# A change to a kernel

A Trainium2 kernel in Tile. Each change is traced through the code before it is run; then its result is given, and at the end why.

## The inputs

From the reference program:

~~~python
D_MODEL = 1024
BATCH = 1
SEQ = 1024
DEPTH = 1
MIX_WIDTH = D_MODEL
RWKV_WIDTH = MIX_WIDTH // 2
RWKV_HEAD = 64
RWKV_HEADS = RWKV_WIDTH // RWKV_HEAD
DECAY_LORA = 64
ICLR_LORA = 64
VMIX_LORA = 32
MLA_WIDTH = MIX_WIDTH - RWKV_WIDTH
MLA_V_HEAD = 64
MLA_HEADS = MLA_WIDTH // MLA_V_HEAD
MLA_NOPE = 64
MLA_ROPE = 32
Q_LORA = 384
KV_LORA = 256
ROPE_THETA = 10000.0
Q_BLOCK = 128
NORM_EPS = 1e-6
GN_EPS = 64e-5
SHIFT_WIDTH = 3 * RWKV_WIDTH + DECAY_LORA + ICLR_LORA
O_GR = SHIFT_WIDTH
O_CQ = O_GR + RWKV_WIDTH
O_CKV = O_CQ + Q_LORA
O_KR = O_CKV + KV_LORA
O_GM = O_KR + MLA_ROPE
IN_WIDTH = O_GM + MLA_WIDTH
kernel_name = 'hymba_rwkv7_mla_adaln_block'
_first_inputs = setup_inputs
~~~

The reference program's inputs, by name, type and shape:

~~~text
x: float32 [1, 1024, 1024]
c: float32 [1, 1024]
positions: int32 [1, 1024]
norm_g: float32 [1, 1024]
w_ada: float32 [1, 1024, 3072]
b_ada: float32 [1, 3072]
w_in: float32 [1, 1024, 3360]
w_vmix_down: float32 [0, 1024, 32]
mu_shift: float32 [1, 1664]
mu_vmix: float32 [0, 32]
w0: float32 [1, 512]
w_decay_up: float32 [1, 64, 512]
a0: float32 [1, 512]
w_iclr_up: float32 [1, 64, 512]
v0: float32 [0, 512]
w_vmix_up: float32 [0, 32, 512]
k_k: float32 [1, 512]
k_a: float32 [1, 512]
r_k: float32 [1, 8, 64]
lnx_w: float32 [1, 512]
lnx_b: float32 [1, 512]
q_norm_g: float32 [1, 384]
kv_norm_g: float32 [1, 256]
w_uq: float32 [1, 384, 768]
w_ukv: float32 [1, 256, 1024]
w_out: float32 [1, 1024, 1024]
final_g: float32 [1024]
~~~

## The kernel

This version passes the check below. Parts that the changes do not touch are left out, as marked.

~~~python
import math
from contextlib import ExitStack, contextmanager
import numpy as np
import concourse.bass as bass
import concourse.tile as tile
from concourse import mybir
from concourse._compat import with_exitstack
F32 = mybir.dt.float32
F32R = mybir.dt.float32r
BF16 = mybir.dt.bfloat16
I32 = mybir.dt.int32
AF = mybir.ActivationFunctionType
ALU = mybir.AluOpType
AX = mybir.AxisListType
PSUM = bass.MemoryType.PSUM
DRAM = bass.MemoryType.DRAM
P = 128
S = 1024
D = 1024
NK = D // P
HALF = 512
H = 8
NP = 4
RW = 512
C = 64
NC_ = S // C
O_LORA = 1536
O_GR = 1664
O_CQ = 2176
O_CKV = 2560
O_KR = 2816
O_GM = 2848
EPS = 1e-6
# ... lines 34 to 41 stand in the diff
ORDER = tuple((s, i) for s in range(2) for i in range(8))
EARLY = 58
# ... lines 44 to 57 stand in the diff
         ("inv", 1), ("sgn", 1), ("hs_a", 1), ("hs_b", 1), ("ones", 1), ("pw", 1)]
_COL = {}
for _n, _k in _COLS:
    _COL[_n] = sum(k for _, k in _COLS[: len(_COL)])
NCOL = sum(k for _, k in _COLS)
_CST = [("ident", 128), ("blk", 128), ("cum", 128), ("m_a", 128), ("m_b", 128), ("caus", 128)]
_CS = {}
for _n, _k in _CST:
    _CS[_n] = (sum(k for _, k in _CST[: len(_CS)]), _k)
NCST = sum(k for _, k in _CST)
@with_exitstack
def hymba_kernel(ctx: ExitStack, tc: tile.TileContext, x, pos, cols, cst, winit, w_ada, b_gate, w_in, w_lora, w0,
                 w_uqn, w_uqr, w_k, w_v, w_out, final_g, out, dbg=None):
    nc = tc.nc
    V, A, G, T, SY = nc.vector, nc.scalar, nc.gpsimd, nc.tensor, nc.sync
    def tap(name, ap):
        if dbg is not None and name in dbg:
            SY.dma_start(dbg[name], ap)
    def pool(stack, name, bufs=1, **kw):
        if kw.get("space") is not DRAM:
            kw["reuse_waits"] = "tile"
        return stack.enter_context(tc.tile_pool(name=name, bufs=bufs, **kw))
    const = pool(ctx, "const")
    dram = pool(ctx, "dram", space=DRAM)
# ... lines 82 to 84 left out
    def col(name, i=0):
        return colt[:, _COL[name] + i: _COL[name] + i + 1]
    def cs(name):
        a, n = _CS[name]
        return cstt[:, a: a + n]
    ident = cs("ident")
    identb = const.tile([P, P], BF16, name="identb")
    causb = const.tile([P, P], BF16, name="causb")
    rs = [const.tile([P, 8], F32, name=f"rs{i}") for i in range(2)]
    d_cos = dram.tile([P, S], F32, name="d_cos")
# ... lines 95 to 100 stand in the diff
    d_c = [dram.tile([P, S], F32, name=f"d_c{p}") for p in range(5)]
    d_kr = dram.tile([2, 32, S], F32, name="d_kr")
    d_n = [dram.tile([32, 32, 32], F32, name=f"d_n{i}") for i in range(8)]
    d_w = [dram.tile([32, 32, 32], F32, name=f"d_w{i}") for i in range(8)]
    d_qr = dram.tile([2, H, 32, S], F32, name="d_qr")
    held = ExitStack()
    ch = pool(held, "ch", side="right")
# ... lines 108 to 110 left out
    hTh = [hpool.tile([P, S], F32R, name=f"hTh{k}") for k in range(NK)]
    hTl = [hpool.tile([P, S], F32R, name=f"hTl{k}") for k in range(NK)]
    w_in_r = w_in.rearrange("(k p) n -> p k n", p=P)
    def load_w(c0, m, dst=wpool, nb=4, src=wpool, nr=WRAW):
        parts = []
        for q in range(2):
            ks = slice(q * 4, q * 4 + 4)
            raw = src.tile([P, 4, P], F32, tag="wraw", name="wraw", bufs=nr)
            hi = dst.tile([P, 4, P], F32R, tag="whi", name="whi", bufs=nb - 1)
            lo = dst.tile([P, 4, P], F32R, tag="wlo", name="wlo", bufs=nb - 1)
            SY.dma_start(raw[:, :, :m], w_in_r[:, ks, c0:c0 + m])
            A.copy(hi[:, :, :m], raw[:, :, :m])
            G.tensor_tensor(lo[:, :, :m], raw[:, :, :m], hi[:, :, :m].bitcast(F32), ALU.subtract)
            parts.append((hi, lo))
        return parts
    def mm3(ps, m, w, hsl, k, first, last):
        hi, lo = w[k // 4]
        a, b = hTh[k][:, hsl], hTl[k][:, hsl]
        T.matmul(ps[:m], lhsT=hi[:, k % 4, :m], rhs=a, start=first, stop=False)
        T.matmul(ps[:m], lhsT=hi[:, k % 4, :m], rhs=b, start=False, stop=False)
        T.matmul(ps[:m], lhsT=lo[:, k % 4, :m], rhs=a, start=False, stop=last)
# ... lines 132 to 136 left out
    psA = pool(banks_a, "psA", 2, space=PSUM)
    left = ExitStack()
    lwp = pool(left, "lwp")
    LW = lwp.tile([P, S], F32, name="LW")
    hpi = lwp.tile([P, 1], F32, name="hpi")
    V.memset(hpi[:], math.pi / 2)
    a0h = lwp.tile([P, 4], F32, name="a0h")
    V.tensor_scalar(a0h[:], colt[:, _COL["a0"]:_COL["a0"] + 4], 0.5, None, ALU.mult)
    kah = lwp.tile([P, 4], F32, name="kah")
    V.tensor_scalar(kah[:], colt[:, _COL["k_a"]:_COL["k_a"] + 4], 0.5, None, ALU.mult)
    kam = lwp.tile([P, 4], F32, name="kam")
    V.tensor_scalar(kam[:], kah[:], -1.0, 1.0, ALU.mult, ALU.add)
    omu = lwp.tile([P, 13], F32, name="omu")
    V.tensor_scalar(omu[:], colt[:, _COL["mu"]:_COL["mu"] + 13], -1.0, 1.0, ALU.mult, ALU.add)
# ... lines 151 to 157 stand in the diff
        def g(*a):
            with tc.high_priority(offset=EVAC):
                f(*a)
        return g
    def evac_shift(ti, dest):
# ... lines 163 to 174 stand in the diff
                cy = evp.tile([P, 1], F32, tag="cy", name="cy", bufs=4)
                V.tensor_scalar(cy[:], ps[:, HALF - 1:HALF], col("mu", ti), None, ALU.mult)
# ... lines 177 to 184 stand in the diff
    def evac_gate(dst):
        @first
        def f(h, ps):
            tg = etile("tg")
            A.activation(tg[:], ps[:], AF.Tanh, scale=0.5)
            V.scalar_tensor_tensor(tg[:], tg[:], 1.0, ps[:], ALU.add, ALU.mult)
            SY.dma_start(dst[:, h * HALF:(h + 1) * HALF], tg[:])
        return f
    cc = colt[:, _COL["c"]:_COL["c"] + 8]
    csil = const.tile([P, 8], F32, name="csil")
    A.activation(csil[:], cc, AF.Tanh, scale=0.5)
# ... lines 196 to 202 stand in the diff
              for i, t in enumerate(("rq", "rq", "rq", "KB", "KB", "ST", "ST", "N"))]
        bs1 = st.tile([P, 8], F32, name="bs1")
        V.tensor_scalar(bs1[:], colt[:, _COL["b_scale"]:_COL["b_scale"] + 8], 1.0, None, ALU.add)
        def load_ada(kt):
            parts = []
            for q in range(4):
                t = ch.tile([P, 2, 2, P], F32, tag="GA", name="wa", bufs=CB["GA"])
# ... lines 210 to 213 left out
        def load_x(i):
            SY.dma_start(xt[i][:], x[i * P:(i + 1) * P, :])
            ss = st.tile([P, 1], F32, tag="ss", name="ss", bufs=8)
            A.activation(hTl[i][:], xt[i][:], AF.Square, accum_out=ss[:])
            V.tensor_scalar(ss[:], ss[:], 1.0 / D, EPS, ALU.mult, ALU.add)
            G.tensor_tensor(ss[:], ss[:], col("pw"), ALU.pow)
            V.tensor_scalar(xt[i][:], xt[i][:], ss[:], None, ALU.mult)
        def modulation(kt):
            w = wa.pop(kt)
            ma = st.tile([P, 2, P], F32, tag="ma", name="ma", bufs=2)
            V.tensor_scalar(ma[:], w[0], csil[:, 0:1], None, ALU.mult)
            for e in range(1, 8):
                V.scalar_tensor_tensor(ma[:], w[e], csil[:, e:e + 1], ma[:], ALU.mult, ALU.add)
            mp = psA.tile([P, 2], F32, tag="rp", name="mp")
            for g in range(2):
                T.matmul(mp[:, g:g + 1], lhsT=ma[:, g, :], rhs=col("ones"), start=True, stop=True)
            sc = st.tile([P, 2], F32, tag="sc", name="sc", bufs=3)
            V.tensor_scalar(sc[:, 0:1], mp[:, 0:1], col("b_shift", kt), None, ALU.add)
            V.tensor_scalar(sc[:, 1:2], mp[:, 1:2], bs1[:, kt:kt + 1], col("norm_g", kt), ALU.add, ALU.mult)
            scs[kt] = sc
        def turn_x(kt, h):
            hs = slice(h * HALF, (h + 1) * HALF)
            sc = scs[kt]
            tp = psA.tile([P, HALF], F32, tag="rp", name="tp")
            for j in range(4):
                T.transpose(tp[:, j * P:(j + 1) * P], xt[h * 4 + j][:, kt * P:(kt + 1) * P], ident)
            hf = st.tile([P, HALF], F32, tag="hf", name="hf", bufs=2)
            A.activation(hf[:], tp[:], AF.Identity, scale=sc[:, 1:2], bias=sc[:, 0:1])
            A.copy(hTh[kt][:, hs], hf[:])
# ... lines 243 to 251 left out
        V.tensor_copy(identb[:], ident)
        V.tensor_copy(causb[:], cs("caus"))
        ws = [load_w(GROUP[0][0], P)]
        ws.append(load_w(GROUP[1][0], P, src=st))
        for i in range(4, 8):
            load_x(i)
        ws.append(load_w(GROUP[2][0], P, st, 3, st))
        acc = [[(psM if m == 0 else psA).tile([P, HALF], F32, tag=t, name=f"acc{m}{h}", bufs=1 if m == 1 else 2)
                for h, t in enumerate(tags)] for m, tags in enumerate((("mm", "mm"), ("rc", "ry"), ("rt", "rt")))]
# ... lines 261 to 263 left out
        for i, (kt, h) in enumerate(seq):
# ... lines 265 to 271 left out
            for m in range(3):
                mm3(acc[m][h], P, ws[m], slice(h * HALF, (h + 1) * HALF), kt, kt == 0, kt == NK - 1)
        for m in range(3):
            for h in range(2):
                GROUP[m][1](h, acc[m][h])
    for k in range(NK):
        tap(f"hT{k}", hTh[k][:].bitcast(F32))
    tap("LW", LW[:])
    def proj(c0, m, evac):
        def steps(w):
            for h in range(2):
                ps = psM.tile([P, HALF], F32, tag="mm", name="mm")
                for k in range(NK):
                    mm3(ps, m, w, slice(h * HALF, (h + 1) * HALF), k, k == 0, k == NK - 1)
                    if k == NK - 1:
                        evac(h, ps)
                    yield
# ... lines 289 to 295 stand in the diff
                cr = etile("craw")
                A.copy(cr[:], ps[:])
                SY.dma_start(d_c[base + i][:, h * HALF:(h + 1) * HALF], cr[:])
                sq = etile("csq")
                A.activation(sq[:], ps[:], AF.Square)
                sp = psM.tile([P, 4], F32, tag="mm", name="lps")
                for j in range(4):
                    T.matmul(sp[:, j:j + 1], lhsT=sq[:, j * P:(j + 1) * P], rhs=col("ones"), start=True, stop=True)
                r = rs[which][:, h * 4:h * 4 + 4]
                if i == 0:
                    V.tensor_copy(r, sp[:])
                else:
                    V.tensor_tensor(r, r, sp[:], ALU.add)
                if i == n - 1:
                    V.tensor_scalar(r, r, 1.0 / (n * P), EPS, ALU.mult, ALU.add)
                    G.tensor_tensor(r, r, col("pw").to_broadcast([P, 4]), ALU.pow)
            return f
        return [proj(c0 + i * P, P, ev(i)) for i in range(n)]
    def scale_ckv():
        for h in range(2):
            hs = slice(h * HALF, (h + 1) * HALF)
            dg = etile("dg")
            for i in range(4):
                js = slice(i * P, (i + 1) * P)
                A.activation(dg[:, js], ident, AF.Copy, scale=rs[1][:, h * 4 + i:h * 4 + i + 1])
# ... lines 321 to 323 left out
            for i in range(4):
                js = slice(i * P, (i + 1) * P)
                T.matmul(ps[:, js], lhsT=col("ones").to_broadcast([P, P]), rhs=dg[:, js], start=True, stop=True)
            for i in (3, 4):
                t = etile("cr")
# ... lines 329 to 332 left out
    def tables():
        lim = 3.1415925
        for h in range(2):
            hs = slice(h * HALF, (h + 1) * HALF)
            pi_ = etile("pi_")
            SY.dma_start(pi_[:].bitcast(I32), pos[:, hs].to_broadcast([P, HALF]))
            ang = etile("ang")
            V.tensor_copy(ang[:], pi_[:].bitcast(I32))
            V.tensor_scalar(ang[:], ang[:], col("inv"), None, ALU.mult)
            yield
            nn = etile("nn")
            V.tensor_scalar(nn[:], ang[:], 1.0 / (2 * math.pi), 12582912.0, ALU.mult, ALU.add)
            V.tensor_scalar(nn[:], nn[:], 12582912.0, None, ALU.subtract)
            for part in (6.25, 0.033203125, 2 * math.pi - 6.25 - 0.033203125):
                V.scalar_tensor_tensor(ang[:], nn[:], -part, ang[:], ALU.mult, ALU.add)
# ... lines 348 to 350 left out
            A.activation(nn[:], nn[:], AF.Sin, scale=-1.0, bias=hpi[:])
            A.activation(ang[:], ang[:], AF.Sin, scale=col("sgn"))
# ... lines 353 to 355 left out
    def rotate(x, n, hs, dst, tile=None, tabs=None):
        swap = [(i + 16) % 32 for i in range(32)]
        tile = tile or (lambda nm, dt=F32: evp.tile([P, HALF], dt, tag="e2", name=nm, bufs=3))
# ... lines 359 to 361 left out
        for i, (t, d) in enumerate(((x, d_cos), (y, d_sin))):
            if tabs is None:
# ... lines 364 to 368 left out
        V.tensor_tensor(x, x, y, ALU.add)
        hi = tile("rh", F32R)[0:n]
        lo = tile("rl", F32R)[0:n]
        A.copy(hi, x)
        V.tensor_tensor(lo, x, hi.bitcast(F32), ALU.subtract)
        SY.dma_start(dst[0], hi.bitcast(F32))
        SY.dma_start(dst[1], lo.bitcast(F32))
    def krope():
        def ev(h, ps):
            hs = slice(h * HALF, (h + 1) * HALF)
            kr = etile("kraw")
            A.copy(kr[0:32], ps[0:32])
            rotate(kr, 32, hs, [d_kr[j, :, hs] for j in range(2)])
        return proj(O_KR, 32, ev)
    tm = pool(left, "tm")
    kbp = pool(top, "kbp", side="right")
    TTs = [ch.tile([P, 8, C], F32, name=f"TT{i}") for i in range(2)]
    for t in TTs:
        for a in (32, 96):
            G.memset(t[a:a + 32, :, 0:32], 0.0)
    def t2(nm, shape=(P, 8, C)):
# ... lines 390 to 417 stand in the diff
        ps = psA.tile([P, HALF], F32, tag="rp", name="nps")
        for i in range(4):
            T.matmul(ps[:, 2 * i:2 * i + 2], lhsT=sq[:, i * P:(i + 1) * P], rhs=cs("blk")[:, ::64],
                     start=True, stop=True)
        rn = tm.tile([P, 8], F32, tag="rn", name="rn", bufs=2)
        V.tensor_scalar(rn[:], ps[:, 0:8], 1e-24, None, ALU.max)
        G.tensor_tensor(rn[:], rn[:], col("pw").to_broadcast([P, 8]), ALU.pow)
# ... lines 425 to 431 stand in the diff
        for i in range(4):
            T.matmul(flat(ps)[:, i * P:(i + 1) * P], lhsT=z[:, i, :], rhs=cs("cum"), start=True, stop=True)
        E = tm.tile([P, 8, C + 1], F32, tag="E", name="E")
        G.memset(E[:, :, 0:1], 1.0)
        A.activation(E[:, :, 1:], ps[:], AF.Exp, scale=-KAPPA)
        Ei = t2("Ei")
        A.activation(Ei[:], ps[:], AF.Exp, scale=KAPPA)
# ... lines 439 to 472 stand in the diff
            for s in range(2):
# ... lines 474 to 480 stand in the diff
            un["GA"][s][q] = ga
            V.tensor_tensor(ga[:], pp[s][:], mk[:, None, :].to_broadcast([P, 4, P]), ALU.mult)
            for b in range(2):
                rr = slice(s * 64 + b * 32, s * 64 + b * 32 + 32)
                SY.dma_start(dn[s, q, b], ga[rr, :, b * 32:b * 32 + 32])
    def alloc_b(un):
        un["KB"] = ch.tile([P, 2, 8, C], F32, tag="KB", name="KB", bufs=CB["KB"])
        un["ST"] = ch.tile([P, 8, 2, C], F32, tag="ST", name="ST", bufs=CB["ST"])
    def turn_kb(un):
        ps = [psA.tile([P, 8, C], F32, tag="rt", name="tps") for _ in range(2)]
        for c in range(8):
            for s in range(2):
                rows = slice(s * 64, s * 64 + 64)
                T.transpose(ps[s][:, c, :], un["kb"][rows, c, :, :].rearrange("p a t -> p (a t)"), ident[rows, rows])
        for s in range(2):
            A.activation(un["KB"][:, s], ps[s][:], AF.Copy, scale=col("hs_b" if s else "hs_a"))
    def turn_v(un, q):
        qs = slice(q * 4, q * 4 + 4)
        ps = psA.tile([64, 4, P], F32, tag="rt", name="vps")
        for i in range(4):
            c = q * 4 + i
            T.transpose(ps[:, i, :], un["v"][:, c * C:(c + 1) * C], ident)
# ... lines 503 to 509 stand in the diff
        W = ch.tile([P, 8, 32], F32, tag="W", name="W")
        SY.dma_start(W[:].rearrange("p i t -> p (i t)"), winit)
        tp = ch.tile([P, 128], F32, tag="wtmp", name="wtmp")
        for u in range(31):
            n, m = u // 4 + 1, 31 - u
            t = tp[:, :n * m].rearrange("p (i t) -> p i t", i=n)
            V.tensor_tensor(t, W[:, 0:n, u:u + 1].to_broadcast([P, n, m]),
                            N[:, u:u + 1, u + 1:32].to_broadcast([P, n, m]), ALU.mult)
            V.tensor_tensor(W[:, 0:n, u + 1:32], W[:, 0:n, u + 1:32], t, ALU.subtract)
        d = d_w[i][:].rearrange("n (i q) t -> q n i t", q=4)
# ... lines 520 to 527 stand in the diff
        for s in range(2):
            a = s * 64
            SY.dma_start(W1[a:a + 32], dw[s, 0])
            SY.dma_start(TT[a + 32:a + 64, :, 32:64], dw[s, 1])
            SY.dma_start(TT[a:a + 32, :, 0:32], dw[s, 0])
            V.transpose(flat(T1)[a:a + 32], flat(W1)[a:a + 32])
    def tmat(un):
        GA, TT, T1 = un["GA"], un["TT"], un["T1"]
        ps = psA.tile([P, 8, 32], F32, tag="rt", name="y1ps")
        for c in range(8):
            for s in range(2):
                a = s * 64
                T.matmul(ps[a + 32:a + 64, c, :], lhsT=GA[s][c // 4][a:a + 32, c % 4, 32:64], rhs=T1[a:a + 32, c, :],
                         start=True, stop=True)
        Y1 = ch.tile([P, 8, 32], F32, tag="Y1", name="Y1")
        A.mul(Y1[32:64], ps[32:64], -1.0)
        V.tensor_scalar(Y1[96:128], ps[96:128], -1.0, None, ALU.mult)
        yield
        ps = psA.tile([P, 8, 32], F32, tag="rt", name="y2ps")
        for c in range(8):
            for s in range(2):
                a = s * 64
                T.matmul(ps[a:a + 32, c, :], lhsT=Y1[a + 32:a + 64, c, :], rhs=TT[a + 32:a + 64, c, 32:64],
# ... lines 551 to 611 stand in the diff
        V.tensor_reduce(s1[:], ys[:], AX.X, ALU.add)
        V.tensor_scalar(s1[:], s1[:], 1.0 / C, None, ALU.mult)
        G.tensor_tensor(ys[:], ys[:], s1[:, :, None].to_broadcast([P, 8, C]), ALU.subtract)
        yield
        y2 = evp.tile([P, 8, C], F32, tag="p2", name="y2", bufs=2)
        A.activation(y2[:], ys[:], AF.Square)
        s2 = evp.tile([P, 8], F32, tag="s2", name="s2")
        V.tensor_reduce(s2[:], y2[:], AX.X, ALU.add)
        V.tensor_scalar(s2[:], s2[:], 1.0 / C, GN_EPS, ALU.mult, ALU.add)
        G.tensor_tensor(s2[:], s2[:], col("pw").to_broadcast([P, 8]), ALU.pow)
# ... lines 622 to 628 stand in the diff
            for s in range(2):
                rows = slice(s * 64, s * 64 + 64)
                A.activation(y2[rows, q * 4:q * 4 + 4, :], ps[:, :, rows], AF.Identity,
# ... lines 632 to 644 stand in the diff
    def gate_m(p):
        return proj(O_GM + p * P, P, evac_gate(d_gm[p]))
    st2, st2b = ctx.enter_context(ExitStack()), ExitStack()
    lat = {}
    def split_to(hi, lo, src, hi_eng="act", lo_eng="dve"):
        if hi_eng == "act":
            A.copy(hi, src)
        else:
            G.tensor_scalar(hi, src, 1.0, 1.0, ALU.mult, ALU.mult)
        (V if lo_eng == "dve" else G).tensor_tensor(lo, src, hi.bitcast(F32), ALU.subtract)
    def load_c(n, base, nm):
        cpool[nm] = pool(st2, nm)
        chi, clo = [[cpool[nm].tile([P, S], F32R, tag="c", name=f"{nm}{w}{i}", bufs=2 * n) for i in range(n)] for w in "hl"]
        for h in range(2):
            hs = slice(h * HALF, (h + 1) * HALF)
            for i in range(n):
                t = etile("cr")
# ... lines 662 to 664 left out
    def load_up(w, g, n, c0, m, tag, raws, his, bufs=1):
        hi = his.tile([P, n, m], F32R, tag=tag + "h", name=tag + "h", bufs=bufs)
        lo = his.tile([P, n, m], F32R, tag=tag + "l", name=tag + "l", bufs=bufs)
# ... lines 668 to 671 left out
        for k in range(n):
            raw = raw_[k]
            G.tensor_scalar(raw, raw, col(g, k), 1.0, ALU.mult, ALU.mult)
            split_to(hi[:, k], lo[:, k], raw)
        return hi, lo
    def up(ps, n, w, c0, m, ct, hs):
        hi, lo = w
        chi, clo = ct
        for k in range(n):
            T.matmul(ps, lhsT=hi[:, k, c0:c0 + m], rhs=chi[k][:, hs], start=k == 0, stop=False)
            T.matmul(ps, lhsT=hi[:, k, c0:c0 + m], rhs=clo[k][:, hs], start=False, stop=False)
            T.matmul(ps, lhsT=lo[:, k, c0:c0 + m], rhs=chi[k][:, hs], start=False, stop=k == n - 1)
            if k < n - 1:
                yield
    def load_qk(hp, raws=etile):
        return (load_up(w_k, "kv_g", 2, hp * P, P, "wk", raws, b1), load_up(w_uqn, "q_g", 3, hp * P, P, "wq", raws, b1))
    def heads_qk(hp, w, bank):
        wk, wq = w
        for n, w, ct, dst in ((2, wk, lat["ckv"], KT), (3, wq, lat["cq"], QT)):
            for h in range(2):
# ... lines 692 to 694 left out
                for s in range(2):
                    rows = slice(s * 64, s * 64 + 64)
# ... lines 697 to 708 left out
    def latents():
# ... lines 710 to 713 left out
        lat["wr"] = [load_up(w_uqr, "q_g", 3, 0, P, "wq", etile, b1)]
# ... lines 715 to 718 left out
    def values():
        nonlocal Vt
        right.close()
        Vt = pool(st2, "vt").tile([P, 8, NP, 2, 2, C], F32R, name="Vt")
        ckv = lat["ckv"]
        with ExitStack() as s2:
            b2 = pool(s2, "b2v")
            def raws(nm):
                return b2.tile([P, HALF], F32, tag="raw", name=nm, bufs=4)
            def qrope(i, h):
                hs = slice(h * HALF, (h + 1) * HALF)
# ... lines 730 to 732 left out
                A.copy(q1[:], ps[:])
                rotate(q1, P, hs, [d_qr[j, 4 * i:4 * i + 4, :, hs].rearrange("h r t -> (h r) t") for j in range(2)],
                       lambda nm, dt=F32: b2.tile([P, HALF], dt, tag=nm, name=nm, bufs=2), tabs)
# ... lines 736 to 739 left out
            for d in (d_cos, d_sin):
                tabs.append(b2.tile([P, S], F32, name="tabs", tag="tabs", bufs=2))
                SY.dma_start(tabs[-1][:], d[:])
            yield from qrope(0, 0)
            for i in range(8):
                ps = psM.tile([P, HALF], F32, tag="mm", name="vps")
                ts_ = slice(i * P, (i + 1) * P)
# ... lines 747 to 752 left out
                pv = ps[:].rearrange("p (a b d) -> p a b d", b=2, d=C)
                vi = Vt[:, i].rearrange("p n a b d -> p n (a b) d")
                A.copy(vi[:, :, 0:4:3, :], pv)
                V.tensor_tensor(vi[:, :, 1:3, :], pv, vi[:, :, 0:4:3, :].bitcast(F32), ALU.subtract)
                yield
                if i in (0, 2, 4):
                    yield from qrope((i + 2) // 4, (i + 2) // 2 % 2)
            w = load_qk(0, raws)
# ... lines 761 to 767 stand in the diff
            gs = wpool.tile([1, 256], F32, tag="gs", name="gs")
            SY.dma_start(gs[:], b_gate[:, qs])
            ag = wpool.tile([P, 256], F32, tag="ag", name="ag")
            for e in range(8):
                wg = wpool.tile([P, 256], F32, tag="wg", name="wg", bufs=2)
# ... lines 773 to 777 left out
                else:
                    V.scalar_tensor_tensor(ag[:], wg[:], csil[:, e:e + 1], ag[:], ALU.mult, ALU.add)
            yield
            gp = psM.tile([1, 256], F32, tag="mm", name="gp")
            T.matmul(gp[:], lhsT=col("ones"), rhs=ag[:], start=True, stop=True)
            with tc.high_priority(offset=EVAC):
                V.tensor_tensor(gs[:], gp[:], gs[:], ALU.add)
# ... lines 785 to 794 stand in the diff
        for i, (_, steps) in enumerate(tiles):
            if i + 1 < len(tiles):
                ws.append(tiles[i + 1][0]())
# ... lines 798 to 804 stand in the diff
            yield from steps(ws[i])
        while not turned:
# ... lines 807 to 813 stand in the diff
            at_.setdefault(j, []).append(f)
        if n < 8:
            g = prep(units[n])
            for j in PREP[late(n)]:
                put(j, lambda g=g: next(g, None))
# ... lines 819 to 837 stand in the diff
    fill = filler()
# ... lines 839 to 853 stand in the diff
            while debt >= 1:
                next(fill, None)
                debt -= 1
        assert not at_, at_.keys()
    for _ in fill:
# ... lines 859 to 862 left out
    for p in range(NP):
# ... lines 864 to 872 left out
    at = pool(st3, "at", 2, side="right")
# ... lines 874 to 880 left out
    def scores(hp, s, i):
# ... lines 882 to 884 left out
        qs = slice(i * P, (i + 1) * P)
        sp = psB.tile([P, S], F32, tag="s", name="sp", bufs=2)
# ... lines 887 to 895 left out
    def softmax_a(i, sp):
        n = (i + 1) * P
        mx = at.tile([P, 1], F32, tag="mx", name="mx", bufs=4)
        V.reduce_max(mx[:], sp[:, 0:n], axis=AX.X)
# ... lines 900 to 953 left out
    def load_wo(n, k, hi, lo, pool_=None, gb=None):
# ... lines 955 to 964 left out
    def omm(ps, n, k, i, first, last):
        ts_ = slice(i * P, (i + 1) * P)
        hi, lo = wo[n, k]
        T.matmul(ps, lhsT=yh[k][:, ts_], rhs=hi, start=first, stop=False)
        T.matmul(ps, lhsT=yh[k][:, ts_], rhs=lo, start=False, stop=False)
        T.matmul(ps, lhsT=yl[k][:, ts_], rhs=hi, start=False, stop=last)
    def ctile(nm, name):
        return cpool[nm].tile([P, S], F32R, tag="c", name=name, bufs=6 if nm == "cq" else 4)
# ... lines 973 to 994 left out
    with tc.high_priority(offset=0):
# ... lines 996 to 1040 left out
    for _ in fill:
# ... lines 1042 to 1050 left out
    late = ExitStack()
# ... lines 1052 to 1086 left out
        with tc.high_priority(offset=400):
# ... lines 1088 to 1090 left out
        ps = psC.tile([P, HALF], F32, tag="po", name="po")
# ... lines 1092 to 1128 left out
    same = (i[:, None] // 64) == (i[None, :] // 64)
    m, s, t = (i // 64)[:, None], (i % 64)[:, None], (i % 64)[None, :]
    tri = np.where((i // 64)[None, :] == 0, s < t, s <= t)
    one = np.float32(1)
# ... lines 1133 to 1164 left out
~~~

## The check

Each version is built for the chip and then run in the instruction-level simulator with its race detector on. The run must end, and the outputs must be finite and agree with the reference within bounds. A version can fail by a data race, a semaphore race, a deadlock, NaN or inf, wrong values, a read of memory that it has not written, or a refusal by the build. The simulator fills memory that was never written with NaN and refuses most reads of bytes that still belong to an earlier tile. Tile gives a tile its slot at its first write; tiles of one tag take their slots in the order in which the code first writes them, while other ready work may be reordered; a deadlock over slots is found when the kernel is built.

## Change 1, to the kernel above

~~~diff
--- before.py
+++ after.py
@@ -34,8 +34,8 @@
 GN_EPS = 64e-5
 KAPPA = math.exp(-0.5)
 QUICK = (20, 100)
-BKR = 6
-BV = 4
+BKR = 4
+BV = 2
 CB = {"GA": 10, "rq": 3, "KB": 2, "ST": 2, "N": 1}
 AHEAD = 2
 PTB = 3
@@ -44,14 +44,17 @@
 AHS = (58, 59)
 QKS = (1, 2, 3, 4, 5, 6, 8, 9, 10, 11, 12)
 WRAW = 2
-PREP = ((0, 0, 1, 2, 3, 5, 5, 7), (9, 9, 10, 11, 12, 14, 14, 16))
-PROD = ((8, 13), (17, 21))
-TURN = (2, 5, 6)
-POST = (1, 1, 5, 5, 8)
-TMAT = ((13, 15), (15, 17))
+PREP = ((0, 0, 1, 2, 3, 15, 15), (4, 4, 5, 6, 7, 13, 13), (9, 9, 10, 11, 12, 14, 14), (0, 0, 1, 2, 3, 5, 5))
+PROD = ((17, 19), (15, 18), (17, 21), (9, 13))
+BONUS = (12, 1, 1)
+TURN = ((2, 13, 14), (2, 5, 6), (2, 5, 6))
+FETCH = (11, 8, 11, 1)
+TMAT = ((16, 18), (15, 17), (15, 17), (13, 15))
+POST = ((1, 1, 5, 5, 8), (0, 0, 9, 9, 13))
 EVAC = 120
-STEPS = (16, 16, 24, 24, 24, 24, 24, 24, 24, 24, 9)
-RATE = (2.3, 2.3, 2, 2, 2.2, 2, 2, 2, 1.7, 0.4, 1)
+QT_ = 256
+STEPS = (20, 20, 24, 24, 24, 24, 24, 24, 24, 24, 14)
+RATE = (2.3, 2.2, 1.69, 1.69, 1.69, 1.69, 1.69, 1.69, 1.69, 1.69, 1)
 SCALE = 96 ** -0.5
 _COLS = [("c", 8), ("norm_g", 8), ("b_shift", 8), ("b_scale", 8), ("mu", 13), ("a0", 4), ("k_k", 4),
          ("k_a", 4), ("r_k", 4), ("lnx_w", 8), ("lnx_b", 8), ("q_g", 3), ("kv_g", 2),
@@ -95,6 +98,7 @@
     d_sin = dram.tile([P, S], F32, name="d_sin")
     d_gate = dram.tile([1, D], F32, name="d_gate")
     d_bv = [dram.tile([P, S], F32, name=f"d_bv{p}") for p in range(NP)]
+    d_rkv = {(n, p): dram.tile([P, S], F32, name=f"d_{n}{p}") for n in "rkv" for p in range(NP)}
     d_y = [dram.tile([P, S], F32, name=f"d_y{p}") for p in range(NP)]
     d_gr = [dram.tile([P, S], F32, name=f"d_gr{p}") for p in range(NP)]
     d_gm = [dram.tile([P, S], F32, name=f"d_gm{p}") for p in range(NP)]
@@ -151,7 +155,7 @@
     rkvp = pool(left, "rkvp")
     top = ExitStack()
     vp = pool(top, "vp", side="right")
-    rkv = {}
+    stored = set()
     def etile(nm):
         return evp.tile([P, HALF], F32, tag="e2", name=nm, bufs=3)
     def first(f):
@@ -163,12 +167,7 @@
         carry = []
         @first
         def f(h, ps):
-            if dest is None:
-                o = etile("pst")
-            else:
-                o = (vp if dest[1] == "v" else rkvp).tile([P, HALF], F32, tag="v" if dest[1] == "v" else "kr", name=f"rkv_{dest}_{h}",
-                              bufs=BV if dest[1] == "v" else BKR)
-                rkv[dest + (h,)] = o
+            o = etile("pst")
             A.activation(o[:], ps[:], AF.Copy, scale=omu[:, ti:ti + 1])
             V.scalar_tensor_tensor(o[:, 1:], ps[:, 0:HALF - 1], col("mu", ti), o[:, 1:], ALU.mult, ALU.add)
             if h == 0:
@@ -177,8 +176,11 @@
                 carry.append(cy)
             else:
                 V.tensor_tensor(o[:, 0:1], o[:, 0:1], carry[0][:], ALU.add)
-            if dest is None:
-                hs = slice(h * HALF, (h + 1) * HALF)
+            hs = slice(h * HALF, (h + 1) * HALF)
+            if dest is not None:
+                SY.dma_start(d_rkv[dest][:, hs], o[:])
+                stored.add(dest + (h,))
+            else:
                 A.activation(LW[0:64, hs], o[0:64], AF.Tanh)
                 A.copy(LW[64:128, hs], o[64:128])
         return f
@@ -196,7 +198,7 @@
     V.scalar_tensor_tensor(csil[:], csil[:], 1.0, cc, ALU.add, ALU.mult)
     V.tensor_scalar(csil[:], csil[:], 0.5, None, ALU.mult)
     w_ada_r = w_ada.rearrange("(e p) n -> p e n", p=P)
-    GROUP = [(O_LORA, evac_shift(12, None)), (RW, evac_shift(4, (0, "k"))), (0, evac_shift(0, (0, "r")))]
+    GROUP = [(O_LORA, evac_shift(12, None)), (RW, evac_shift(4, ("k", 0))), (RW + P, evac_shift(5, ("k", 1)))]
     with ExitStack() as s0:
         st = pool(s0, "st0")
         xt = [ch.tile([P, D], F32, tag=t, name=f"xt{i}", bufs=CB[t])
@@ -289,7 +291,7 @@
         return lambda: load_w(c0, m), steps
     def shift_tile(p, nm):
         ti = {"r": 0, "k": 4, "v": 8}[nm] + p
-        return proj(ti * P, P, evac_shift(ti, (p, nm)))
+        return proj(ti * P, P, evac_shift(ti, (nm, p)))
     def latent(which, c0, n, base):
         def ev(i):
             def f(h, ps):
@@ -390,28 +392,40 @@
         return tm.tile(list(shape), F32, tag="t2", name=nm, bufs=5)
     def flat(t):
         return t[:].rearrange("p c t -> p (c t)")
+    def pairs(un):
+        return [(a, 2 * un["g"] + a, slice(a * QT_, (a + 1) * QT_)) for a in range(2)]
+    def load_rkv(un, nm):
+        t = (vp if nm == "v" else rkvp).tile([P, 2 * QT_], F32, tag="v" if nm == "v" else "kr", name=nm,
+                                             bufs=BV if nm == "v" else BKR)
+        for a, p, aq in pairs(un):
+            assert (nm, p, un["t"] // 2) in stored, (nm, p, un)
+            SY.dma_start(t[:, aq], d_rkv[nm, p][:, un["ts"]])
+        return t
     def prep(un):
-        p, h = un["p"], un["h"]
-        hs = slice(h * HALF, (h + 1) * HALF)
-        cp = slice(p * P, (p + 1) * P)
-        r, k = (rkv.pop((p, n, h)) for n in "rk")
-        wl = tm.tile([P, P], F32, tag="wl", name="wl", bufs=2)
-        SY.dma_start(wl[:], w_lora[:, cp])
-        w0b = tm.tile([P, P], F32, tag="w0b", name="w0b", bufs=2)
-        SY.dma_start(w0b[:], w0[:, cp].to_broadcast([P, P]))
+        cp = slice(un["g"] * 2 * P, (un["g"] + 1) * 2 * P)
+        k = load_rkv(un, "k")
+        wl = tm.tile([P, 2, P], F32, tag="wl", name="wl")
+        SY.dma_start(wl[:].rearrange("p a n -> p (a n)"), w_lora[:, cp])
+        w0b = tm.tile([P, 2, P], F32, tag="w0b", name="w0b")
+        SY.dma_start(w0b[:].rearrange("p a n -> p (a n)"), w0[:, cp].to_broadcast([P, 2 * P]))
         sq = t2("sq", (P, HALF))
-        A.activation(sq[:], k[:], AF.Square, scale=col("k_k", p))
+        for a, p, aq in pairs(un):
+            A.activation(sq[:, aq], k[:, aq], AF.Square, scale=col("k_k", p))
         yield
         ps = psA.tile([P, 4, P], F32, tag="rp", name="zps")
         aps = psA.tile([P, HALF], F32, tag="rp", name="aps")
-        T.matmul(aps[:], lhsT=wl[64:128], rhs=LW[64:128, hs], start=True, stop=True)
-        for i in range(4):
-            T.matmul(ps[:, i, :], lhsT=LW[0:64, h * HALF + i * P:h * HALF + (i + 1) * P], rhs=wl[0:64],
-                     start=True, stop=True)
+        t0 = un["t"] * QT_
+        for a in range(2):
+            T.matmul(aps[:, a * QT_:(a + 1) * QT_], lhsT=wl[64:128, a, :], rhs=LW[64:128, t0:t0 + QT_], start=True, stop=True)
+            for i in range(2):
+                T.matmul(ps[:, a * 2 + i, :], lhsT=LW[0:64, t0 + i * P:t0 + (i + 1) * P], rhs=wl[0:64, a, :],
+                         start=True, stop=True)
         z = t2("z", (P, 4, P))
-        V.tensor_tensor(z[:], ps[:], w0b[:, None, :].to_broadcast([P, 4, P]), ALU.add)
+        V.tensor_tensor(z[:].rearrange("p (a i) n -> p a i n", a=2), ps[:].rearrange("p (a i) n -> p a i n", a=2),
+                        w0b[:, :, None, :].to_broadcast([P, 2, 2, P]), ALU.add)
         ta = t2("ta")
-        A.activation(flat(ta), aps[:], AF.Tanh, scale=0.5, bias=a0h[:, p:p + 1])
+        for a, p, aq in pairs(un):
+            A.activation(flat(ta)[:, aq], aps[:, aq], AF.Tanh, scale=0.5, bias=a0h[:, p:p + 1])
         A.activation(z[:], z[:], AF.Tanh, scale=0.5)
         V.tensor_scalar(z[:], z[:], 0.5, 0.5, ALU.mult, ALU.add)
         yield
@@ -425,7 +439,8 @@
         yield
         A.copy(sq[:].rearrange("p (a c) -> p a c", c=C), rn[:, :, None].to_broadcast([P, 8, C]))
         kw = t2("kw")
-        V.tensor_scalar(kw[:], ta[:], kah[:, p:p + 1], kam[:, p:p + 1], ALU.mult, ALU.add)
+        for a, p, aq in pairs(un):
+            V.tensor_scalar(flat(kw)[:, aq], flat(ta)[:, aq], kah[:, p:p + 1], kam[:, p:p + 1], ALU.mult, ALU.add)
         V.tensor_tensor(flat(kw), flat(kw), k[:], ALU.mult)
         yield
         ps = psA.tile([P, 8, C], F32, tag="rp", name="cps")
@@ -439,34 +454,39 @@
         eL = ch.tile([P, 8], F32, tag="eL", name="eL", bufs=4)
         G.tensor_copy(eL[:], E[:, :, C])
         yield
+        r = load_rkv(un, "r")
         ps = psA.tile([P, HALF], F32, tag="rp", name="kps")
         for i in range(4):
             T.transpose(ps[:, i * P:(i + 1) * P], sq[:, i * P:(i + 1) * P], ident)
         kn = t2("kn")
-        V.scalar_tensor_tensor(flat(kn), k[:], col("k_k", p), ps[:], ALU.mult, ALU.mult)
+        for a, p, aq in pairs(un):
+            V.scalar_tensor_tensor(flat(kn)[:, aq], k[:, aq], col("k_k", p), ps[:, aq], ALU.mult, ALU.mult)
         kb = kbp.tile([P, 8, 2, C], F32, tag="kb", name="kb", bufs=2)
         rq = ch.tile([P, 8, 2, C], F32, tag="rq", name="rq", bufs=CB["rq"])
         G.tensor_tensor(rq[:, :, 1, :], r[:].rearrange("p (c t) -> p c t", t=C), E[:, :, 1:], ALU.mult)
         for s in range(2):
             rows = slice(s * 64, s * 64 + 64)
             G.tensor_tensor(kb[rows, :, 1 - s, :], kw[rows], Ei[rows], ALU.mult)
-        V.scalar_tensor_tensor(flat(kw), r[:], col("r_k", p), flat(kw), ALU.mult, ALU.mult)
+        un["kwr"] = kwr = tm.tile([P, HALF], F32, tag="kwr", name="kwr")
+        for a, p, aq in pairs(un):
+            V.scalar_tensor_tensor(kwr[:, aq], r[:, aq], col("r_k", p), flat(kw)[:, aq], ALU.mult, ALU.mult)
         yield
         V.tensor_tensor(rq[:, :, 0, :], kn[:], E[:, :, 0:C], ALU.mult)
         V.scalar_tensor_tensor(kn[:], ta[:], 1.0, kn[:], ALU.add, ALU.mult)
         V.tensor_tensor(kb[0:64, :, 0, :], kn[0:64], Ei[0:64], ALU.mult)
         V.tensor_tensor(kb[64:128, :, 1, :], kn[64:128], Ei[64:128], ALU.mult)
-        yield
+        un.update(eL=eL, rq=rq, kb=kb, GA=[[None, None], [None, None]])
+        yield
+    def bonus(un):
         ps = psA.tile([P, HALF], F32, tag="rp", name="bps")
-        T.matmul(ps[:], lhsT=cs("blk"), rhs=flat(kw), start=True, stop=True)
-        v = rkv.pop((p, "v", h))
+        T.matmul(ps[:], lhsT=cs("blk"), rhs=un["kwr"][:], start=True, stop=True)
+        v = un["v"] = load_rkv(un, "v")
         bv = t2("bv0", (P, HALF))
         V.tensor_tensor(bv[:], ps[:], v[:], ALU.mult)
-        SY.dma_start(d_bv[p][:, hs], bv[:])
-        un.update(eL=eL, rq=rq, kb=kb, v=v, GA=[[None, None], [None, None]])
-        yield
+        for a, p, aq in pairs(un):
+            SY.dma_start(d_bv[p][:, un["ts"]], bv[:, aq])
     def products(un, q):
-        p, h, kb, rq = un["p"], un["h"], un["kb"], un["rq"]
+        kb, rq = un["kb"], un["rq"]
         pp = [psA.tile([P, 4, P], F32, tag="rp", name="gps") for _ in range(2)]
         for i in range(4):
             c = q * 4 + i
@@ -474,7 +494,7 @@
                 rows = slice(s * 64, s * 64 + 64)
                 T.matmul(pp[s][:, i, :], lhsT=kb[rows, c, :, :].rearrange("p a t -> p (a t)"),
                          rhs=rq[rows, c, :, :].rearrange("p a t -> p (a t)"), start=True, stop=True)
-        dn = d_n[2 * p + h][:].rearrange("(s q c b) i j -> s q b i c j", s=2, q=2, b=2)
+        dn = d_n[un["n"]][:].rearrange("(s q c b) i j -> s q b i c j", s=2, q=2, b=2)
         for s in range(2):
             mk = cs("m_b" if s else "m_a")
             ga = ch.tile([P, 4, P], F32, tag="GA", name="GA", bufs=CB["GA"])
@@ -503,7 +523,7 @@
         A.copy(un["ST"][64:128, qs, 0, :], ps[:, :, 0:64])
         A.copy(un["ST"][0:64, qs, 1, :], ps[:, :, 64:128])
     def invert(un):
-        i = 2 * un["p"] + un["h"]
+        i = un["n"]
         N = ch.tile([P, 32, 32], F32, tag="N", name="N", bufs=CB["N"])
         for q in range(4):
             SY.dma_start(N[q * 32:(q + 1) * 32], d_n[i][:])
@@ -520,8 +540,8 @@
         for q in range(4):
             SY.dma_start(d[q], W[q * 32:(q + 1) * 32])
     def fetch(un):
-        i = 2 * un["p"] + un["h"]
-        TT = un["TT"] = TTs[un["h"]]
+        i = un["n"]
+        TT = un["TT"] = TTs[i % 2]
         dw = d_w[i][:].rearrange("(s c b) i j -> s b i c j", s=2, b=2)
         W1 = ch.tile([P, 8, 32], F32, tag="W1", name="W1")
         T1 = un["T1"] = ch.tile([P, 8, 32], F32, tag="T1", name="T1")
@@ -551,61 +571,62 @@
                          start=True, stop=True)
         A.copy(TT[0:32, :, 32:64], ps[0:32])
         V.tensor_copy(TT[64:96, :, 32:64], ps[64:96])
-        for q in range(2):
-            A.copy(GA[0][q][0:64, :, 0:C], un["rq"][0:64, q * 4:q * 4 + 4, 0, :])
-            A.copy(GA[1][q][64:128, :, 0:C], un["rq"][64:128, q * 4:q * 4 + 4, 0, :])
         yield
     @contextmanager
     def quick(un):
-        with tc.high_priority(offset=QUICK[un["p"] == NP - 1]):
+        with tc.high_priority(offset=QUICK[un["n"] > 5]):
             yield
     def chain(un, nxt):
-        p, h = un["p"], un["h"]
         ST, GA, TT, KB, rq, eL = (un[n] for n in ("ST", "GA", "TT", "KB", "rq", "eL"))
         lo, hi = slice(0, 64), slice(64, 128)
         rows = (lo, hi)
-        if h == 0:
-            G.memset(ST[0:64, 0, 0, :], 0.0)
-            G.memset(ST[64:128, 0, 1, :], 0.0)
-        rcs = psA.tile([P, 2, 3, C], F32, tag="rc", name="rc", bufs=1)
+        Sv = un.get("S")
+        ps = psA.tile([P, 3, 2, C], F32, tag="rc", name="rc", bufs=1)
         Y = un["Y"] = psA.tile([P, 8, C], F32, tag="ry", name="Y", bufs=1)
-        for c in range(8):
-            ps = rcs[:, c % 2]
-            last = c == 7 and nxt is None
-            for s in range(2):
-                T.matmul(ps[rows[s], 0, :], lhsT=GA[s][c // 4][:, c % 4, 0:C], rhs=ST[:, c, s, :],
-                         start=True, stop=True)
-            X = ch.tile([P, C], F32, tag="X", name="X", bufs=2)
+        for i in range(4):
+            last = i == 3 and nxt is None
+            cc = [a * 4 + i for a in range(2)]
+            for a in range(2):
+                for s in range(2):
+                    T.matmul(ps[rows[s], 0, a, :], lhsT=GA[s][a][rows[1 - s], i, 0:C], rhs=ST[rows[1 - s], cc[a], s, :],
+                             start=True, stop=Sv is None)
+                for s in range(2 if Sv else 0):
+                    T.matmul(ps[rows[s], 0, a, :], lhsT=rq[rows[s], cc[a], 0, :], rhs=Sv[rows[s], a, :],
+                             start=False, stop=True)
+            X = ch.tile([P, 2, C], F32, tag="X", name="X", bufs=2)
             with quick(un):
-                A.copy(X[:], ps[:, 0, :])
-            for s in range(2):
-                st = ST[rows[s], c, s, :]
-                T.matmul(Y[rows[s], c, :], lhsT=rq[rows[s], c, 1, :], rhs=st, start=True, stop=False)
-            yield
-            for s in range(2):
-                T.matmul(ps[rows[s], 1, :], lhsT=TT[rows[s], c, :], rhs=X[rows[s], :], start=True, stop=True)
-            if not last:
+                A.copy(X[:], ps[:, 0])
+            yield
+            for a in range(2):
                 for s in range(2):
-                    T.matmul(ps[rows[s], 2, :], lhsT=ident[rows[s], rows[s]], rhs=ST[rows[s], c, s, :],
+                    T.matmul(ps[rows[s], 1, a, :], lhsT=TT[rows[s], cc[a], :], rhs=X[rows[s], a, :], start=True, stop=True)
+            with quick(un):
+                A.mul(ST[lo, i:8:4, 0, :], ps[lo, 1], -1.0)
+                A.mul(ST[hi, i:8:4, 1, :], ps[hi, 1], -1.0)
+            yield
+            Sn = None if last else ch.tile([P, 2, C], F32, tag="S", name="S", bufs=2)
+            for a in range(0 if last else 2):
+                for s in range(2 if Sv else 0):
+                    T.matmul(ps[rows[s], 2, a, :], lhsT=ident[rows[s], rows[s]], rhs=Sv[rows[s], a, :],
                              start=True, stop=False)
-            with quick(un):
-                A.mul(ST[lo, c, 0, :], ps[lo, 1, :], -1.0)
-                A.mul(ST[hi, c, 1, :], ps[hi, 1, :], -1.0)
-            yield
-            if not last:
                 for s in range(2):
-                    T.matmul(ps[rows[s], 2, :], lhsT=KB[:, s, c, :], rhs=ST[:, c, s, :], start=False, stop=True)
-                dst, cn = (ST, c + 1) if c < 7 else (nxt["ST"], 0)
+                    T.matmul(ps[rows[s], 2, a, :], lhsT=KB[:, s, cc[a], :], rhs=ST[:, cc[a], s, :],
+                             start=Sv is None, stop=True)
                 with quick(un):
-                    A.mul(dst[lo, cn, 0, :], ps[lo, 2, :], eL[lo, c:c + 1])
-                    A.mul(dst[hi, cn, 1, :], ps[hi, 2, :], eL[hi, c:c + 1])
-            for s in range(2):
-                T.matmul(Y[rows[s], c, :], lhsT=GA[s][c // 4][:, c % 4, C:2 * C], rhs=ST[:, c, s, :],
-                         start=False, stop=True)
-            yield
+                    A.mul(Sn[:, a], ps[:, 2, a], eL[:, cc[a]:cc[a] + 1])
+            for a in range(2):
+                for s in range(2 if Sv else 0):
+                    T.matmul(Y[rows[s], cc[a], :], lhsT=rq[rows[s], cc[a], 1, :], rhs=Sv[rows[s], a, :],
+                             start=True, stop=False)
+                for s in range(2):
+                    T.matmul(Y[rows[s], cc[a], :], lhsT=GA[s][a][:, i, C:2 * C], rhs=ST[:, cc[a], s, :],
+                             start=Sv is None, stop=True)
+            Sv = Sn
+            yield
+        if nxt:
+            nxt["S"] = Sv
     def post(un):
-        p, h, Y = un["p"], un["h"], un["Y"]
-        hs = slice(h * HALF, (h + 1) * HALF)
+        Y = un["Y"]
         ys = evp.tile([P, 8, C], F32, tag="p2", name="ys", bufs=2)
         A.copy(ys[:], Y[:])
         s1 = evp.tile([P, 8], F32, tag="s1", name="s1")
@@ -622,7 +643,8 @@
         G.tensor_tensor(ys[:], ys[:], s2[:, :, None].to_broadcast([P, 8, C]), ALU.mult)
         yield
         for q in range(2):
-            last = p == NP - 1 and h == 1
+            last = un["n"] == 7
+            p = 2 * un["g"] + q
             ps = (psM if last else psA).tile([64, 4, P], F32, tag="mm" if last else "rt", name="ytps")
             for i in range(4):
                 T.transpose(ps[:, i, :], ys[:, q * 4 + i, :], ident)
@@ -632,13 +654,16 @@
                              scale=col("lnx_w", 2 * p + s)[0:64], bias=col("lnx_b", 2 * p + s)[0:64])
             yield
         bv = evp.tile([P, HALF], F32, tag="p2", name="bv", bufs=2)
-        SY.dma_start(bv[:], d_bv[p][:, hs])
+        for a, p, aq in pairs(un):
+            SY.dma_start(bv[:, aq], d_bv[p][:, un["ts"]])
         y2f = y2[:].rearrange("p c t -> p (c t)")
         G.tensor_tensor(y2f, bv[:], y2f, ALU.add)
         gr = evp.tile([P, HALF], F32, tag="p2", name="gr", bufs=2)
-        SY.dma_start(gr[:], d_gr[p][:, hs])
+        for a, p, aq in pairs(un):
+            SY.dma_start(gr[:, aq], d_gr[p][:, un["ts"]])
         V.tensor_tensor(gr[:], y2f, gr[:], ALU.mult)
-        SY.dma_start(d_y[p][:, hs], gr[:])
+        for a, p, aq in pairs(un):
+            SY.dma_start(d_y[p][:, un["ts"]], gr[:, aq])
         yield
     def gate_r(p):
         return proj(O_GR + p * P, P, evac_gate(d_gr[p]))
@@ -761,7 +786,7 @@
         qk_tiles(pool(st2b, "qk0"), 0)
         yield from heads_qk(0, w, lambda: psM.tile([P, HALF], F32, tag="mm", name="qkps"))
     cpool, Vt, b1 = {}, None, None
-    units = [dict(p=i // 2, h=i % 2) for i in range(8)]
+    units = [dict(n=i, g=i // 4, t=i % 4, ts=slice(i % 4 * QT_, (i % 4 + 1) * QT_)) for i in range(8)]
     def gate_row():
         for q in range(4):
             qs = slice(q * 256, (q + 1) * 256)
@@ -785,10 +810,9 @@
             V.tensor_scalar(gs[:], gs[:], 0.5, None, ALU.mult)
             SY.dma_start(d_gate[:, qs], gs[:])
         yield
-    tiles = [shift_tile(0, "v"), shift_tile(1, "k"), shift_tile(1, "r"), shift_tile(1, "v")]
-    tiles += latent(1, O_CKV, 2, 3) + [gate_r(0)] + [shift_tile(2, n) for n in "krv"]
-    tiles += [gate_r(1), krope(), gate_r(2)] + [shift_tile(3, n) for n in "krv"]
-    tiles += latent(0, O_CQ, 3, 0) + [gate_r(3)] + [gate_m(i) for i in range(4)]
+    tiles = [shift_tile(p, n) for n in "rv" for p in range(2)] + [gate_r(0), gate_r(1)]
+    tiles += [shift_tile(p, n) for n in "krv" for p in (2, 3)] + latent(1, O_CKV, 2, 3)
+    tiles += [krope(), gate_r(2), gate_r(3)] + latent(0, O_CQ, 3, 0) + [gate_m(i) for i in range(4)]
     def filler():
         ws = [tiles[0][0]()]
         gr, tb = gate_row(), tables()
@@ -798,7 +822,7 @@
             if i >= 6:
                 next(tb, None)
                 next(tb, None)
-            if i == 11:
+            if i == 16:
                 yield from scale_ckv()
             if i >= 3:
                 next(gr, None)
@@ -807,7 +831,7 @@
             yield
         yield from values()
     def late(n):
-        return 2 <= n <= 6
+        return min(n, 2) + (n == 7)
     def after(n):
         at_ = {}
         def put(j, f):
@@ -819,19 +843,23 @@
             for j, q in zip(PROD[late(n)], range(2)):
                 put(j, lambda q=q: products(units[n], q))
             put(PROD[late(n)][1], lambda: invert(units[n]))
+        if n == 7:
+            put(8, lambda: bonus(units[7]))
         if 1 <= n < 9:
             un = units[n - 1]
             put(0, lambda: alloc_b(un))
-            put(11 if late(n - 1) else 1, lambda: fetch(un))
-            put(TURN[0], lambda: turn_kb(un))
-            for j, q in zip(TURN[1:], range(2)):
+            if n < 8:
+                put(BONUS[min(n - 1, 2)], lambda: bonus(un))
+            put(FETCH[late(n - 1)], lambda: fetch(un))
+            put(TURN[min(n - 1, 2)][0], lambda: turn_kb(un))
+            for j, q in zip(TURN[min(n - 1, 2)][1:], range(2)):
                 put(j, lambda q=q: turn_v(un, q))
             g2 = tmat(un)
             for j in TMAT[late(n - 1)]:
                 put(j, lambda g2=g2: next(g2, None))
         if 3 <= n < 11:
             g3 = post(units[n - 3])
-            for j in POST:
+            for j in POST[n == 10]:
                 put(j, lambda g3=g3: next(g3, None))
         return at_
     turned, la = [], latents()
@@ -839,15 +867,15 @@
     debt = 0.0
     for n in range(11):
         at_ = after(n)
-        rec = chain(units[n - 2], units[n - 1] if n % 2 == 0 else None) if 2 <= n < 10 else None
+        rec = chain(units[n - 2], units[n - 1] if n not in (5, 9) else None) if 2 <= n < 10 else None
         for j in range(STEPS[n]):
-            if rec is not None:
+            if rec is not None and j % 2 == 0:
                 next(rec, None)
             for f in at_.pop(j, ()):
                 f()
-            if (n, j) == (7, PREP[0][-1] + 1):
+            if (n, j) == (7, 20):
                 next(la)
-            if (n, j) == (8, TURN[2]):
+            if (n, j) == (8, TURN[2][2]):
                 next(la)
                 turned.append(1)
             debt += RATE[n]
~~~

### Trace

**Step 1. Hunks in order.**
- Constants: `BKR` 6→4, `BV` 4→2, and new `PREP`, `PROD`, `BONUS`, `TURN`, `FETCH`, `TMAT`, `POST`, `QT_`, `STEPS`, `RATE`.
- `d_rkv`: twelve DRAM tiles. `evac_shift` stores r, k, v there through tag `e2`. `GROUP` now yields k0 and k1.
- `prep`: a unit is two head pairs by 256 tokens. `wl` and `w0b` are [P,2,P] in one slot; `kwr` is new.
- `bonus` is split out. `products`, `invert`, `fetch` index by `un["n"]`.
- `tmat` loses the copies of `rq` into `GA`.
- `chain`: state moves to tag `S`, with one PSUM tile `ps` [P,3,2,C] (tag `rc`) and `Y` (tag `ry`).
- `post`, `units`, `tiles`, `after` and the main loop follow.

**Step 2. Are the r, k, v bytes stored before they are loaded?** Each `proj` tile takes 16 fill steps.
- Unit 0 loads r at n=0, j=15, after 34 fills; r1's first half ends at 24.
- `bonus(0)` at n=1, j=12 comes after 46+26=72 fills; v1's first half ends at 56.
- Unit 4 starts at n=4, j=9 after about 186; k3's first half ends at 120 and r3's at 152. Its v, at n=5, has 211 against 184.

`assert (nm, p, un["t"] // 2) in stored` holds in all of these. `post` of unit 4 reads `d_gr` at n=7, j=8 after about 306, against 264 plus the yields of `scale_ckv`. That leaves ample room.

**Step 3. Do `kwr` (one slot) and tag `t2` (five) turn over?** Segment 6 of `prep` writes `kwr`. Unit 1 does so at n=1, j=13; `bonus(0)` reads at j=12. Unit 2 writes at j=14 of n=2, after `bonus(1)` at j=1. Unit 7 writes at j=5 of n=7, after `bonus(6)` at j=1, and `bonus(7)` runs at j=8. For `t2` at n=1, j=12, the live tiles are sq, ta, kw, Ei, and `bv` is the fifth; `kn` follows once the transposes release `sq`. `v` is loaded at 12 and turned at 13 and 14. These tags close.

**Step 4. Can `GA` deadlock with 10 slots?** Each unit takes four. At n=2, units 0 and 1 hold eight, `products(2,0)` at j=17 makes ten, and `products(2,1)` at j=21 wants two more. `GA[s][a]` now stays live for both `a` until the last chain segment at j=22, where formerly `c//4` freed half at midpoint. So the write at j=21 waits on reads emitted at j=22. Do those reads need anything behind the stalled write? They need `ST`, `KB`, `eL`, `rq`, `TT`, `S`, `rc` and `ry`, none of it from unit 2. Ready work may pass, so there is a delay and no cycle. `S` with two slots also turns over: all reads of `Sv` precede the write two trips later. `rq` has three slots for units n, n-1, n-2.

**Step 5. Is the algebra kept?** For s=0, `kb[:, :, 1]` is kw·Ei, so rows 64–127 of `GA[0]` are the kw products; `turn_v` puts v in `ST[64:128,…,0]`. `GA[s][a][rows[1 - s], i, 0:C]` against `ST[rows[1 - s], cc[a], s, :]` is that term, and `rq[...,0,:]` with `Sv` is the state term. That replaces the copied rows. `ST[rows[s]]` is written by `A.mul` before the full-height reads, so dropping the memset leaves no unwritten read. Units 0 and 4 get `Sv=None`, and `n not in (5, 9)` breaks the state between groups.

**Step 6. Do the start flags clear a partial sum?** In `ps`, for each `a`, both halves start and then both accumulate before `a=1` starts; finished data stays when bits are cleared. The two halves lie in different quadrants. `Y` opens and closes each chunk in order too. The flags are sound.

**Step 7. What orders the two matmuls of one X sum on the array?** Take n=2, i=1, a=0, with `Sv` set:
- GA, s=0: operand rows 64–127, output partitions 0–63.
- GA, s=1: rows 0–63, output 64–127.
- rq, s=0: rows 0–63, output 0–63, same bank, same bytes as the first.
- rq, s=1: rows 64–127, output 64–127, same bytes as the second.

The first and third are different row tiles writing one bank and quadrant. No semaphore stands between them; both are on TensorE. The Trainium skill's PSUM page says different row tiles may not access one bank at the same time, that software must synchronise them, and that such writes into one bank × quadrant raise `PSUM_COLLISION`. Tile gives two TensorE instructions queue order only and names row tiles as the exception.

**Step 8. Does the matmul in between close it?** GA s=1 shares the row tile of rq s=0, so rq s=0 queues behind it. But GA s=1 itself may run beside GA s=0. The TensorE page says matmuls of different row groups overlap while starting and ending in order. In-order ends do not show that the first write stream has left the bank when the third begins. The second and fourth have nothing of their own row tile between them except GA s=0, which is earlier. They stand adjacent but for rq s=0, in row tiles 0 and 64, both to partitions 64–127. Nothing printed closes this.

**Step 9. Does the rest of the kernel do this?** The old X product read all 128 rows. `zps`/`aps`, `pp[s]` and `turn_kb`'s `ps[s]` give each row tile its own tile; `TT`, `ident` and `rq` into `Y` map rows s to partitions s, so quadrants differ. Only the new X sum crosses. It recurs for every i with a state.

**Step 10. Remaining places.** `next(la)` at (7, 20) comes after `bonus(7)`, the last user of `kwr`; about 326 fills have run against 320 plus the yields of `scale_ckv` for the cq tiles. The body of `latents` is left out. `vp` and `kbp` seem finished by (8, 6), where `turn_v` is emitted first. SBUF shrinks in `kr` and `v` by 8 KiB and grows by about 3 KiB.

**Step 11. Weighing.** Values, slots and load order hold on the printed lines. The open fault is the X sum in `chain`: two row tiles accumulate into one bank and quadrant with only queue order. The forecast is a PSUM bank conflict; the doubt is whether the in-order queue counts as enough for the check.

Verdict before the run: it fails with a data race (chance of passing: 42 in 100).

### Result

The version failed with a data race.

~~~text
PsumBankConflict: PSUM bank conflict (core 0): PE WRITE(rc_1739) and the earlier PE WRITE(rc_1739) both use PSUM bank 2, partitions 0-31, and nothing orders them: the earlier instruction is PE instruction #687 and engine PE is only synchronized with PE instructions through #673. PSUM collision: two Tensor Engine matmuls from different row tiles (stationary operands at SBUF partitions 64 and 0, tiling mode 64x64) write the same PSUM bank quadrant (partitions 0-63 and 0-63) without ordering. The PE array runs different row tiles of one tiling mode concurrently; on trn2 this is NRT error 1004 (PSUM_COLLISION) at 4 or more fp32 columns per matmul and silently wrong sums at 1-2 columns.
Prior Instruction I-1864 :  PE Matmult wait:S[Activation_49]>=117 out=[dt.float32@rc_1739_set:[[384, 64], [1, 64]]] in=[dt.float32@ST_1238_set+65664:[[1024, 64], [1, 64]], dt.float32@GA_1112_set+32896:[[512, 64], [1, 64]]] start_tensor_calc=True stop_tensor_calc=False tile_size=(64, 64) tile_position=(64, 0) 
Current Instruction I-1866 :  PE Matmult out=[dt.float32@rc_1739_set:[[384, 64], [1, 64]]] in=[dt.float32@S_1806_set:[[128, 64], [1, 64]], dt.float32@rq_1076_set+128:[[1024, 64], [1, 64]]] start_tensor_calc=False stop_tensor_calc=True tile_size=(64, 64) tile_position=(0, 0) 
~~~

## Trying a fix

Step 7 found this fault: prior I-1864 is the `GA` matmul for s=0 (row tile 64), current I-1866 the `rq` matmul with `Sv` (row tile 0), both into `rc_1739`, partitions 0-63. A full-height `GA` product, its unused `ST` rows zeroed, removes the second row tile without another PSUM bank.

~~~diff
--- before.py
+++ after.py
@@ -582,4 +582,6 @@
         rows = (lo, hi)
         Sv = un.get("S")
+        G.memset(ST[0:64, :, 0, :], 0.0)
+        G.memset(ST[64:128, :, 1, :], 0.0)
         ps = psA.tile([P, 3, 2, C], F32, tag="rc", name="rc", bufs=1)
         Y = un["Y"] = psA.tile([P, 8, C], F32, tag="ry", name="Y", bufs=1)
@@ -589,5 +591,5 @@
             for a in range(2):
                 for s in range(2):
-                    T.matmul(ps[rows[s], 0, a, :], lhsT=GA[s][a][rows[1 - s], i, 0:C], rhs=ST[rows[1 - s], cc[a], s, :],
+                    T.matmul(ps[rows[s], 0, a, :], lhsT=GA[s][a][:, i, 0:C], rhs=ST[:, cc[a], s, :],
                              start=True, stop=Sv is None)
                 for s in range(2 if Sv else 0):
~~~

The `GA` matmul now spans all 128 rows, followed by `rq` in a 64-row tile, the same sequence that `Y` already uses. The added rows of `GA` are finite and meet zeros in `ST`; `A.mul` replaces those zeros only after the X sum has read them. No tile or bank is added. The risks are the two Pool memsets at each unit's start and a second fault in the later schedule, chiefly around `latents`, whose body is left out. Chance of passing: 73 in 100.

The patched version gave wrong values.

~~~text
output 0 (1, 1024, 1024): relative error 5.511e-01 (under 2e-2 is asked for); farthest at (0, 514, 908): -211.1519012451172 for 699.24072265625
~~~

### A second try, on top of the first

The first fault is gone: no conflict is reported, and wrong values that it hid now show. The largest error is at token 514, the third token of the block with `t` = 2, which needs state from the block before it. `chain` has four trips of three yields, twelve in all. The main loop calls `next(rec, None)` only at even `j`, and `STEPS[n]` is 24 for n = 2 to 9, so there are twelve calls, `j` = 0 to 22. The twelfth stops at the last yield. `nxt["S"] = Sv` stands behind it and would need a thirteenth call, so `un.get("S")` is always `None` and every unit starts from a zero state. The replaced code wrote into `nxt["ST"]` before its last yield. A repair can hand `Sv` over before the yield of trip 3.

~~~diff
--- before.py
+++ after.py
@@ -625,7 +625,7 @@
                              start=Sv is None, stop=True)
             Sv = Sn
-            yield
-        if nxt:
-            nxt["S"] = Sv
+            if i == 3 and nxt:
+                nxt["S"] = Sv
+            yield
     def post(un):
         Y = un["Y"]
~~~

The twelfth call now stores the state before it stops, and the next unit's `chain` reads it at its first call, `j` = 0 of the next segment. Units 0 and 4 still get none, since `n not in (5, 9)` passes `None` before them. Tag `S` holds the carried tile and the new one in its two slots. The added state matmuls in trip 0 repeat the order of the other trips. A further value error elsewhere, hidden by this large one, is the remaining risk. Chance of passing: 86 in 100.

The patched version passed the check.

The run confirms both patches together: no data race and values within bounds; the patched version was not run on a chip. It cures both faults and gives up the half-height `GA` product. The memsets were not tested alone.

The first forecast's "the same sequence that `Y` already uses" is false: within one sum `Y` takes `rq` first, then `GA`. The second's "passes `None` before them" holds for unit 4; before unit 0 no `chain` runs.

## Why change 1 failed

The rule that decides the first fault is in the message and on the Trainium skill's PSUM page: different row tiles of one tiling mode may not write one bank quadrant unsynchronised, and queue order does not separate them. Before the change one 128-row product made the whole X sum, so no second row tile wrote there.

A chip would be harmed (not run): the skill page measured error 1004 at four or more fp32 columns, and here there are 64.

The second fault's rule is Python's: code behind a generator's last `yield` runs only at one more `next`.

The trace in hindsight. The forecast was right, by the right cause: step 7 names the pair, and the result settles step 11's doubt about queue order.

Step 8 is false in "nothing of their own row tile between them": rq s=0, row tile 0 like GA s=1, stands between.

Step 11's "Values, slots and load order hold" is false for the values. The state was never handed over, so units 1–3 and 5–7 started without it; step 5 missed this too. The run after the first patch gave wrong values, and the patched version, which stores `nxt["S"]` before the last yield, passed.

Step 10 rested on the left-out body of `latents`; no run showed a fault there.

To carry over. When a full-height matmul is split into half-height ones, compare the start partitions of the operands of all matmuls of one tiling mode that write one PSUM bank quadrant, whether they accumulate or write other columns: the TensorE queue alone does not keep different row tiles of one tiling mode apart there. When code follows a generator's last yield, count the `next` calls against the yields.
